# Transformer block with gated linear recurrence, two attention branches and routed experts

A Trainium2 kernel in raw Bass, and a series of changes to it. Each change is traced through the code, then its result is given.

Each engine runs its own instruction stream over one large SBUF tensor, `sb`, and eight PSUM banks, and counting semaphores order every transfer between engines. SyncE streams the weights: three front slots are reused under `w_used`, and six expert slots under `gu_ready` and `down_ready`. TensorE projects the tokens, computes the recurrence in levels and the attention in units, and passes results through two `shared` banks that `shared_ready` and `shared_out` count. ScalarE empties most projection banks and evaluates the table functions, VectorE does most of the arithmetic and empties most `shared` entries, and GpSimd applies the rotary tables and cuts out the routing columns of each expert pair. The experts run as eight pairs per pass, and further passes run when an expert has more tokens than `CAP`.

## The inputs

The reference program's inputs, by name, type and shape:

~~~text
x: float32 [1, 256, 1024]
c: float32 [1, 1024]
ctx: float32 [1, 256, 1024]
c_ctx: float32 [1024]
w_ada: float32 [1, 1024, 6144]
b_ada: float32 [1, 6144]
g_mix: float32 [1, 1024]
g_ffn: float32 [1, 1024]
w_in: float32 [1, 1024, 7936]
na_rpb: float32 [1, 8, 15, 31]
hg_lb_logits: float32 [1, 2, 512]
hg_norm_g: float32 [1, 128]
gqa_qnorm_g: float32 [1, 64]
gqa_knorm_g: float32 [1, 64]
w_branch: float32 [1, 3, 512, 1024]
w_out: float32 [1, 1024, 1024]
w_group_router: float32 [1, 1024, 4]
b_group_router: float32 [1, 4]
w_expert_router: float32 [1, 1024, 16]
b_expert_router: float32 [1, 16]
w_exp_gate: float32 [1, 16, 1024, 512]
w_exp_up: float32 [1, 16, 1024, 512]
w_exp_down: float32 [1, 16, 512, 1024]
g_final: float32 [1024]
~~~

## The kernel

This version passes the check below. Parts that the changes do not touch are left out, as marked.

~~~python
import numpy as np
import concourse.bass as bass
from concourse import mybir
from concourse.alu_op_type import AluOpType as ALU
from contextlib import ExitStack
F32 = mybir.dt.float32
I32 = mybir.dt.int32
I8 = mybir.dt.int8
ACT = mybir.ActivationFunctionType
AX = mybir.AxisListType
P = 128
D = 1024
KD = D // P
L = 256
NT = L // P
GRID = 64
ROWS = L // GRID
WR, WC = 8, 16
HD = 64
NH = 8
HGH = 4
NE = 16
NG = 4
EPG = NE // NG
EH = 512
KH = EH // P
CAP = 64
PAIRS = NE // 2
MAXPASS = L // CAP
EPS = 1e-6
QSCALE = HD ** -0.5
NEG = -1e30
RB = ROWS + 2
ROUTES = NG + NE
FRONT = ["ada0", "ada1", "ada2", "ada3", "ff", "fb", "hq", "hg", "hi", "nk", "nq", "nv", "gq", "gkv"]
FRONT += [f"gate{i}" for i in range(6)] + [f"ada{i}" for i in range(4, 12)]
FRONT += ["br0", "br1", "br2", "out0", "out1"]
FSLOTS = 3
SLOTS = 6
SLOT = 4096
FUSES = len(FRONT) // FSLOTS
assert FUSES * FSLOTS == len(FRONT)
def group_fills(name):
    if name[:3] == "ada":
        n = 1
    elif name in ("ff", "fb", "hi", "nk", "nv"):
        n = 4
    elif name[:2] in ("br",):
        n = 4
    else:
        n = 2
    return [(name, i, "dve" if name[:2] in ("br", "ou") else "act") for i in range(n)]
FILLS = [f for g in FRONT[:28] for f in group_fills(g)]
FILLS += [("row2", i, "act") for i in range(2)] + [("row5", i, "act") for i in range(2)]
FILLS += [f for g in FRONT[28:] for f in group_fills(g)]
PBANKS = 3
def fill_no(name, i=0):
    return [f[:2] for f in FILLS].index((name, i))
def emptied(n):
    who = FILLS[n][2]
    return who, sum(f[2] == who for f in FILLS[:n + 1])
LEVELS = 8
UNITS = [(k, t, h) for k in ("na", "gq") for t in range(NT) for h in range(NH)]
SHARED = [("kc", i) for i in range(4)]
# ... lines 65 to 67 left out
STEPS = len(UNITS) + 3
AT_STEP = 2 * NH * NT // 2 + 5
def step_shared(i):
    out = [("pT", i - 1)] if 1 <= i <= len(UNITS) else []
    if i == AT_STEP:
        out += [("aT", 0), ("aT", 1)]
    return out
SHARED += [f for i in range(STEPS) for f in step_shared(i)]
SHARED += [("cT", 0), ("cT", 1)] + [("fT", i) for i in range(4)] + [("sT", i) for i in range(4)]
def shared_no(name, i=0):
    return SHARED.index((name, i))
FILLER = [n for n, f in enumerate(FILLS) if f[0][:4] == "gate" or (f[0][:3] == "ada" and int(f[0][3:]) >= 4)]
FILLER_AT = {i: [] for i in range(STEPS)}
for _j, _n in enumerate(FILLER):
    FILLER_AT[_j * STEPS // len(FILLER)].append(_n)
GATE_FILLS = fill_no("gate5", 1)
def build(nc, d):
    ctx = ExitStack()
    with ctx:
        TOTAL = 52740
        sb = ctx.enter_context(nc.sbuf_tensor("sb", [P, TOTAL], F32))
        banks = [ctx.enter_context(nc.psum_tensor(f"bank{i}", [P, 512], F32)) for i in range(8)]
# ... lines 90 to 93 left out
        def at(start, *dims):
            n = int(np.prod(dims))
            v = sb[:, start:start + n]
            if len(dims) == 2:
                v = v.rearrange("p (a b) -> p a b", b=dims[1])
            if len(dims) == 3:
                v = v.rearrange("p (a b c) -> p a b c", b=dims[1], c=dims[2])
            return v
# ... lines 102 to 107 left out
        X = at(A0 + 7168, 8, L)
        Y = at(A0 + 9216, 8, L)
        sq = at(A0 + 7168, KD, 512)
        probs = at(A0 + 7168, 2, 512)
        probsT = at(A0 + 8192, 2, 512)
        a_nat = at(A0 + 9216, NT, 512)
        gkv = at(A0 + 11264, 4, 256)
        B0 = A0 + (SLOTS - FSLOTS) * SLOT
        hT = at(B0, KD, 2 * L)
        xn, fT = at(B0, NT, D), at(B0 + 2048, KD, L)
        F0 = B0 + 4096
        T_lat = at(F0, 8, L)
        forget = at(F0, 2, 8, L)
        F_ctx = at(F0 + 2048, 8, L)
        Kc = at(F0 + 4096, 8, L)
        kcn = at(F0 + 6144, 8, L)
        g_sq = at(F0 + 4096, 1536)
        g_rot = at(F0 + 4096, NT, 512)
        k_rot = at(F0 + 5120, NT, 128)
        gates = at(F0 + 2048, 3 * KD, L)
        o_sb, o_tmp = at(F0, 4, L), at(F0 + 1024, 4, L)
        SW = at(F0, NT, NE * CAP)
# ... lines 130 to 135 left out
        QR = at(C0 + 1024, 4, L)
# ... lines 137 to 139 left out
        AT = at(C0 + 4096, 6, 512)
# ... lines 141 to 161 left out
        def keep(n, *dims):
            v = at(pos[0], *dims) if dims else at(pos[0], n)
            pos[0] += n
            assert pos[0] <= TOTAL, pos[0]
            return v
        small = keep(SMALL)
        def sm(name):
            o, dims = SM[name]
            return small[:, o:o + int(np.prod(dims))] if len(dims) == 1 else at(E0 + o, *dims)
# ... lines 171 to 192 left out
        masks = ctx.enter_context(nc.sbuf_tensor("masks", [P, 2 * (LEVELS - 1), P], I8))
        passes = ctx.enter_context(nc.sbuf_tensor("passes", [1, 1], I32))
        def sem(name):
            return ctx.enter_context(nc.semaphore(name))
        x_in = [sem("x_in0"), sem("x_in1")]
        c_in, small_in, bias_in, masks_in, xnat_in, glast_in = [sem(n) for n in (
            "c_in", "small_in", "bias_in", "masks_in", "xnat_in", "glast_in")]
        w_in_ = [sem(f"weights_in{i}") for i in range(SLOTS)]
        w_used = sem("weights_used")
        fill_ready = sem("fill_ready")
        out_by = {"act": sem("fill_out_act"), "dve": sem("fill_out_dve")}
        shared_ready, shared_out = sem("shared_ready"), sem("shared_out")
        consts_ready = sem("consts_ready")
        sq_ready, rms_ready, rms_root, c_ready = sem("sq_ready"), sem("rms_ready"), sem("rms_root"), sem("c_ready")
        h_ready = sem("h_ready")
        lb_in, lb_ready = sem("lb_in"), sem("lb_ready")
        silu_hg = sem("silu_hg")
        kc_ready = sem("kc_ready")
        xy_ready = sem("xy_ready")
        hg_read = sem("hg_read")
        o_sq, o_root, b_ready = sem("o_sq"), sem("o_root"), sem("b_ready")
        g_sum, g_root, g_rec, gqa_ready = sem("g_sum"), sem("g_root"), sem("g_rec"), sem("gqa_ready")
# ... lines 215 to 231 left out
        def wait_emptied(eng, n):
            who, count_ = emptied(n)
            eng.wait_ge(out_by[who], count_)
        def slot_value(s):
            return 16 * FUSES if s < FSLOTS else 0
        @block.sync
        def _(sp):
            for i in range(2):
                sp.dma_start(hT[:, 4 * i:4 * i + 4, :], d["xcT"][:, 4 * i:4 * i + 4, :]).then_inc(x_in[i], 16)
            for n, name in enumerate(FRONT):
                if n >= FSLOTS:
                    sp.wait_ge(w_used, n - FSLOTS + 1)
                cols = SLOT // 2 if name == "gkv" else SLOT
                sp.dma_start(slot[n % FSLOTS][:, 0:cols], d["front_w"][n, :, 0:cols]).then_inc(w_in_[n % FSLOTS], 16)
                if name == "nq":
                    sp.dma_start(na_bias, d["na_bias"]).then_inc(bias_in, 16)
                if name == "gate4":
                    sp.wait_ge(shared_out, shared_no("o", 1) + 1)
                    sp.dma_start(x_nat, d["x_nat"]).then_inc(xnat_in, 16)
            def load(s, row):
                sp.dma_start(slot[s], d["expert_w"][bass.ds(row, 1), :, :].rearrange("a p n -> p (a n)")
                             if not isinstance(row, int) else d["expert_w"][row, :, :]).then_inc(w_in_[s], 16)
            def load_pair(before, j, first=False):
                for q, (s, part) in enumerate(((0, 0), (1, 1), (3, 3), (4, 4), (2, 2), (5, 5))):
                    if first and s < FSLOTS:
                        sp.wait_ge(w_used, len(FRONT) - FSLOTS + s + 1)
                    elif first:
                        sp.wait_ge(shared_out, shared_no("cT", 1) + 1)
                    else:
                        sp.wait_ge(gu_ready if part % 3 < 2 else down_ready, before * 2 + 1 + s // 3)
                    load(s, j * 6 + part)
            load_pair(0, 0, first=True)
            with sp.Fori(0, PAIRS - 1) as j:
                load_pair(j, j + 1)
            sp.wait_ge(passes_ready, 2)
            n_pass = sp.value_load(passes[0:1, 0:1], min_val=1, max_val=MAXPASS)
            with sp.If(n_pass > 1):
                with sp.Fori(0, n_pass - 1) as p:
                    with sp.Fori(0, PAIRS) as j:
                        load_pair(p * PAIRS + j + (PAIRS - 1), j)
            sp.wait_ge(fin_ready, 1)
            for t in range(NT):
                if t:
                    sp.wait_ge(fin_ready, t + 1)
                sp.dma_start(d["out"][t * P:(t + 1) * P, :], yacc[:, t, :]).then_inc(stored, 16)
            sp.wait_ge(stored, 16 * NT)
        @block.gpsimd
        def _(pool):
            steps = [0]
            def link(ins):
                steps[0] += 1
                ins.then_inc(p_step, 1)
                pool.wait_ge(p_step, steps[0])
            pool.wait_ge(small_in, 16)
            for c_, s_, g in ((qcos, qsin, "gqn"), (kcos, ksin, "gkn")):
                gn = sm(g).unsqueeze(1).broadcast_to([P, NT, HD])
                gs = sm(g + "_swapped").unsqueeze(1).broadcast_to([P, NT, HD])
                pool.tensor_tensor(c_, sm("cos"), gn, ALU.mult)
                last = pool.tensor_tensor(s_, sm("sin"), gs, ALU.mult)
            last.then_inc(g_tab, 1)
            pool.wait_ge(g_tab, 1)
            pool.wait_ge(g_rec, 1)
            rq = g_ms[:, 0:16].unsqueeze(2).broadcast_to([P, 16, HD])
# ... lines 295 to 314 left out
            pool.wait_ge(modb_ready, 1)
            pool.wait_ge(shared_out, shared_no("o", 1) + 1)
            for r, m in enumerate((2, 5)):
                if r:
# ... lines 319 to 321 left out
                last.then_inc(diag_ready, 1)
            def cut(n, j, first):
                if not first:
                    pool.wait_ge(gather_ready, n)
                src = S_all[:, :, bass.ds(j * P, P)]
                pool.tensor_copy(S_now, src).then_inc(cut_ready, 1)
                if not first:
                    pool.wait_ge(scat_ready, 4 * n)
                srcT = ST_all[:, bass.ds(j, 1), :].rearrange("p a (t c) -> p (a t) c", t=NT)
                pool.tensor_copy(ST_now, srcT).then_inc(cut_ready, 1)
            pool.wait_ge(slots_ready, 2)
            cut(0, 0, True)
            with pool.Fori(1, PAIRS) as j:
                cut(j, j, False)
            pool.wait_ge(passes_ready, 2)
            n_pass = pool.value_load(passes[0:1, 0:1], min_val=1, max_val=MAXPASS)
            with pool.If(n_pass > 1):
                with pool.Fori(1, n_pass) as p:
                    pool.wait_ge(slots_ready, 2 * p + 2)
                    pool.nop()
                    with pool.Fori(0, PAIRS) as j:
                        cut(p * PAIRS + j, j, False)
            pool.nop()
        @block.scalar
        def _(act):
            act.dma_start(cvec, d["cvec"]).then_inc(c_in, 16)
            act.dma_start(small, d["small_w"]).then_inc(small_in, 16)
            act.dma_start(masks[:, :, :], d["level_masks"]).then_inc(masks_in, 16)
            act.wait_ge(c_in, 16)
            act.activation(cvec, cvec, ACT.Silu).then_inc(c_ready, 1)
            for k in range(KD):
                if k % 4 == 0:
                    act.wait_ge(x_in[k // 4], 16)
                act.activation(sq[:, k, :], hT[:, k, :], ACT.Square).then_inc(sq_ready, 1)
            act.wait_ge(rms_ready, 1)
            act.wait_ge(small_in, 16)
            act.activation(rstd_row, pv_bank[:, :], ACT.Sqrt, bias=sm("eps"), scale=1.0 / D).then_inc(rms_root, 1)
            act.wait_ge(lb_in, 1)
            act.activation(lb_e, lb_e, ACT.Exp).then_inc(lb_ready, 1)
            def fill(n):
                name, i, who = FILLS[n]
                assert who == "act"
                ps = proj[n % PBANKS]
                act.wait_ge(fill_ready, n + 1)
                two = ps[:, :].rearrange("p (a b) -> p a b", a=2)
                done = out_by["act"]
                if name[:3] == "ada":
                    g = int(name[3:])
                    act.activation(mod[:, 4 * g:4 * g + 4, :], ps[:, 0:8].rearrange("p (a b) -> p a b", b=2),
                                   ACT.Copy).then_inc(done, 1)
                elif name in ("ff", "fb"):
                    act.activation(forget[:, :, 4 * (name == "fb") + i, :], two, ACT.Sigmoid).then_inc(done, 1)
                elif name in ("hq", "hg"):
                    raw, sig = (QR, sig_q) if name == "hq" else (bT, sig_g)
                    act.activation(raw[:, 2 * i:2 * i + 2, :], two, ACT.Copy)
                    act.activation(sig[:, 2 * i:2 * i + 2, :], two, ACT.Sigmoid).then_inc(done, 1)
                elif name == "hi":
                    act.activation(v_hg[:, i, :], ps[:, :], ACT.Copy).then_inc(done, 1)
                elif name == "nk":
                    act.activation(na_k[:, i, :], ps[:, :], ACT.Copy).then_inc(done, 1)
                elif name == "nq":
# ... lines 383 to 387 left out
                elif name == "gq":
                    act.activation(gq[:, i, :], ps[:, :], ACT.Copy).then_inc(done, 1)
                elif name == "gkv":
                    act.activation(gkv[:, 2 * i:2 * i + 2, :], two, ACT.Copy).then_inc(done, 1)
                elif name[:4] == "gate":
                    c = 4 * int(name[4:]) + 2 * i
                    if c == 0:
                        act.wait_ge(gqa_ready, 1)
                        act.wait_ge(shared_out, shared_no("s0", 1) + 1)
                    act.activation(gates[:, c:c + 2, :], two, ACT.Copy).then_inc(done, 1)
                elif name in ("row2", "row5"):
                    act.activation((row2 if name == "row2" else row5)[:, 512 * i:512 * i + 512], ps[:, :],
                                   ACT.Copy).then_inc(done, 1)
            for n in range(fill_no("gq", 1) + 1):
                fill(n)
            act.wait_ge(shared_out, shared_no("o", 1) + 1)
            act.activation(o_tmp, o_sb, ACT.Square).then_inc(o_sq, 1)
            for i in range(2):
                act.wait_ge(shared_ready, shared_no("osq", i) + 1)
                act.activation(o_tmp[:, 2 * i:2 * i + 2, :],
                               shared[shared_no("osq", i) % 2][:, :].rearrange("p (a b) -> p a b", a=2),
                               ACT.Sqrt, bias=sm("eps"), scale=1.0 / P).then_inc(o_root, 1)
            fill(fill_no("gkv", 0))
            fill(fill_no("gkv", 1))
            act.wait_ge(g_sum, 1)
            act.activation(g_ms, g_ms, ACT.Sqrt, bias=sm("eps"), scale=1.0 / HD).then_inc(g_root, 1)
            for i in range(STEPS):
                if i < len(UNITS):
# ... lines 416 to 430 left out
                act.wait_ge(x1_ready, 2 * NT - NT + t + 1)
                act.activation(xn[:, t, :], x_nat[:, t, :], ACT.Square, accum_out=stat[:, t:t + 1]).then_inc(x1_sum, 1)
            act.wait_ge(x1_sum, NT)
            act.activation(stat[:, 0:NT], stat[:, 0:NT], ACT.Sqrt, bias=sm("eps"), scale=1.0 / D).then_inc(x1_root, 1)
            act.dma_start(g_last, d["g_last"]).then_inc(glast_in, 16)
            act.wait_ge(gexp_in, 1)
            act.activation(r_eg, r_eg, ACT.Exp).then_inc(gexp_out, 1)
            act.wait_ge(gexp_in, 2)
            act.activation(r_d, r_d, ACT.Exp).then_inc(gexp_out, 1)
            def pair(before, first=False):
                n = before + 1
                for e in range(2):
                    act.wait_ge(gu_ready, 2 * n + e + 1)
                    if not first:
                        act.wait_ge(he_ready, 2 * before + e + 1)
                    act.activation(sl[:, e, :], banks[2 + e][:, 0:KH * CAP], ACT.Silu).then_inc(silu_ready, 1)
                act.wait_ge(down_ready, 2 * n + 2)
                if not first:
                    act.wait_ge(scat_ready, 4 * n)
                for i in range(2):
                    act.activation(y_sb[:, 512 * i:512 * i + 512], banks[4 + i][:, :], ACT.Copy).then_inc(y_out, 1)
            pair(-1, True)
            with act.Fori(0, PAIRS - 1) as j:
                pair(j)
            act.wait_ge(passes_ready, 2)
            n_pass = act.value_load(passes[0:1, 0:1], min_val=1, max_val=MAXPASS)
            with act.If(n_pass > 1):
                with act.Fori(PAIRS - 1, n_pass * PAIRS - 1) as j:
                    pair(j)
            for t in range(NT):
                act.wait_ge(fin_sum, t + 1)
                act.activation(SW[:, t, :], x_nat[:, t, :], ACT.Square, accum_out=stat[:, 2 + t:3 + t]).then_inc(a_step, 1)
            act.wait_ge(a_step, NT)
            act.activation(stat[:, 2:4], stat[:, 2:4], ACT.Sqrt, bias=sm("eps"), scale=1.0 / D).then_inc(fin_root, 1)
        @block.tensor
        def _(pe):
            def take_slot(n):
                pe.wait_ge(w_in_[n % FSLOTS], 16 * (n // FSLOTS + 1))
            def lhs(w, k, c, width=512):
                return w[:, k * width + c:k * width + c + P]
# ... lines 471 to 528 left out
            def take_shared(n):
                if n >= 2:
                    pe.wait_ge(shared_out, n - 1)
                return shared[n % 2]
            def level(v):
                pe.wait_ge(xy_ready, v + 1)
                for q in range(4):
                    dr, t = q // 2, q % 2
                    ps = take_shared(shared_no(f"lev{v}", q))
                    for h in range(HGH):
                        j = dr * 4 + h
                        kk = (X if dr else Y)[:, j, t * P:(t + 1) * P]
                        qq = (QR[:, h] if v == 0 else (Y if dr else X)[:, j])[:, t * P:(t + 1) * P]
                        ins = pe.matmul(ps[:, h * P:(h + 1) * P], kk, qq, start=True, stop=True)
                    ins.then_inc(shared_ready, 1)
            def across():
                pe.wait_ge(xy_ready, LEVELS + 1)
                for dr in range(2):
                    ps = take_shared(shared_no("lev8", dr))
                    for h in range(HGH):
                        kk = (X if dr else Y)[:, dr * 4 + h, dr * P:(dr + 1) * P]
                        qq = (Y if dr else X)[:, dr * 4 + h, (1 - dr) * P:(2 - dr) * P]
                        ins = pe.matmul(ps[:, h * P:(h + 1) * P], kk, qq, start=True, stop=True)
                    ins.then_inc(shared_ready, 1)
            def ctx_keys():
                pe.wait_ge(kc_ready, 1)
                for q in range(4):
                    dr, t = q // 2, q % 2
                    ps = take_shared(shared_no("kc", q))
                    for h in range(HGH):
                        ins = pe.transpose(ps[:, h * P:(h + 1) * P], Kc[:, dr * 4 + h, t * P:(t + 1) * P], ident)
                    ins.then_inc(shared_ready, 1)
            def ctx_state():
                pe.wait_ge(shared_out, shared_no("kc", 3) + 1)
                wait_emptied(pe, fill_no("hi", 3))
                for dr in range(2):
                    ps = take_shared(shared_no("s0", dr))
                    for h in range(HGH):
                        for t in range(NT):
                            ins = pe.matmul(ps[:, h * P:(h + 1) * P], kc_tile(dr, t, h), v_hg[:, NT + t, h * P:(h + 1) * P],
                                            start=(t == 0), stop=(t == NT - 1))
                    ins.then_inc(shared_ready, 1)
            def kc_tile(dr, t, h):
                o = F0 + 6144 + ((dr * 2 + t) * HGH + h) * P
                return sb[:, o:o + P]
            def outputs():
                pe.wait_ge(xy_ready, LEVELS + 2)
                pe.wait_ge(shared_out, shared_no("lev8", 1) + 1)
                for i in range(2):
                    ps = take_shared(shared_no("o", i))
# ... lines 579 to 590 left out
            def square_sums():
                pe.wait_ge(o_sq, 1)
                for i in range(2):
                    ps = take_shared(shared_no("osq", i))
                    pe.matmul(ps[:, :], ones, o_tmp[:, 2 * i:2 * i + 2, :].rearrange("p a b -> p (a b)"),
                              start=True, stop=True).then_inc(shared_ready, 1)
            def turn_gqa():
                pe.wait_ge(gqa_ready, 1)
# ... lines 599 to 609 left out
            def scores(u):
# ... lines 611 to 615 left out
                else:
                    if u == 2 * NH:
                        pe.wait_ge(shared_out, shared_no("gkT") + 1)
                    b, q, k = (h // 4) * HD, gqT[:, h % 4, :], gkT
                pe.matmul(score[u % 2][:, :], q[b:b + HD, t * P:(t + 1) * P], k[b:b + HD, :],
                          start=True, stop=True).then_inc(scores_ready, 1)
            def turn_probs(u):
                pe.wait_ge(exp_ready, u + 1)
                ps = take_shared(shared_no("pT", u))
                for c in range(4):
                    ins = pe.transpose(ps[:, c * P:(c + 1) * P], probs[:, u % 2, c * P:(c + 1) * P], ident)
                ins.then_inc(shared_ready, 1)
            def values(u):
                kind, t, h = UNITS[u]
                pe.wait_ge(shared_out, shared_no("pT", u) + 1)
                if u >= NH and h == 0:
                    pe.wait_ge(pv_out, u // NH)
                for c in range(4):
                    v = na_v[:, c, h * HD:(h + 1) * HD] if kind == "na" else \
                        gkv[:, c, P + (h // 4) * HD:P + (h // 4 + 1) * HD]
                    ins = pe.matmul(pv_bank[:, h * HD:(h + 1) * HD], probsT[:, u % 2, c * P:(c + 1) * P], v,
                                    start=(c == 0), stop=(c == 3))
                ins.then_inc(pv_ready, 1)
            def turn_branch(name, src, k_out):
                pe.wait_ge(pv_out, k_out)
                for i in range(2):
                    ps = take_shared(shared_no(name, i))
                    for c in range(2):
                        for t in range(NT):
                            ins = pe.transpose(ps[:, c * L + t * P:c * L + (t + 1) * P],
                                               src[:, t, (2 * i + c) * P:(2 * i + c + 1) * P], ident)
                    ins.then_inc(shared_ready, 1)
# ... lines 648 to 706 left out
            for q in range(4):
# ... lines 708 to 714 left out
                ins.then_inc(shared_ready, 1)
            pe.wait_ge(shared_out, shared_no("fT", 3) + 1)
            pe.wait_ge(pv_out, 4)
            for t in range(NT):
# ... lines 719 to 726 left out
            pe.matmul(pv_bank[:, 96:112], ones, member[:, 0, :], start=True, stop=False)
            pe.matmul(pv_bank[:, 96:112], ones, member[:, 1, :], start=False, stop=True).then_inc(pos_ready, 1)
            def turn_slots(p):
                for q in range(4):
                    n = p * 4 + q
                    if q == 0:
                        pe.wait_ge(slots_ready, p * 2 + 1)
                    if isinstance(p, int) and q < 2:
                        take_shared(shared_no("sT", q))
                    else:
                        pe.wait_ge(shared_out, shared_no("sT") + n - 1)
                    ps = shared[(shared_no("sT") + q) % 2]
                    for c in range(4):
# ... lines 740 to 753 left out
            def weights(n, s):
                pe.wait_ge(w_in_[s], slot_value(s) + 16 * (n + 1))
            def gate_up(before, e, first=False):
                n = before + 1
                if e == 0:
# ... lines 759 to 761 left out
                if not first:
                    pe.wait_ge(he_ready, 2 * before + e + 1)
                for g in range(2):
                    for c in range(KH):
# ... lines 766 to 769 left out
                ins.then_inc(gu_ready, 1)
            def down(n, e, first=False):
                weights(n, 3 * e + 2)
                pe.wait_ge(he_ready, 2 * n + e + 1)
                if e == 0 and not first:
                    pe.wait_ge(y_out, 2 * n)
                for i in range(2):
                    for k in range(KH):
                        ins = pe.matmul(banks[4 + i][e * CAP:(e + 1) * CAP, :], he[:, e, k * CAP:(k + 1) * CAP],
                                        slot[3 * e + 2][:, k * D + i * 512:k * D + (i + 1) * 512],
                                        start=(k == 0), stop=(k == KH - 1))
                ins.then_inc(down_ready, 1)
            def scatter(n):
                pe.wait_ge(y_out, 2 * n + 2)
                pe.wait_ge(cut_ready, 2 * n + 2)
                for q in range(4):
# ... lines 786 to 790 left out
                    pe.matmul(banks[6 + i][:, :], ST_now[:, t, :], y_sb[:, i * 512:(i + 1) * 512],
                              start=True, stop=True).then_inc(scat_ready, 1)
            def one_pass(p):
                turn_slots(p)
                n0 = p * PAIRS
                first = isinstance(p, int)
                if first:
                    pe.wait_ge(pos_ready, 1)
                gather(n0)
                gate_up(n0 - 1, 0, first)
                gate_up(n0 - 1, 1, first)
                gather(n0 + 1)
                down(n0, 0, first)
                down(n0, 1, first)
                with pe.Fori(0, PAIRS - 2) as j:
                    before = n0 + j
                    gate_up(before, 0)
                    scatter(before)
                    gate_up(before, 1)
                    gather(before + 2)
                    down(before + 1, 0)
                    down(before + 1, 1)
                before = n0 + PAIRS - 2
                gate_up(before, 0)
                scatter(before)
                gate_up(before, 1)
                down(before + 1, 0)
                down(before + 1, 1)
                scatter(before + 1)
# ... lines 820 to 827 left out
        def _(dve):
            steps = [0]
            def link(ins):
                steps[0] += 1
                ins.then_inc(v_step, 1)
                dve.wait_ge(v_step, steps[0])
# ... lines 834 to 889 left out
            dve.wait_ge(out_by["act"], emptied(fill_no("hg", 1))[1])
            dve.tensor_tensor(bT, bT, sig_g, ALU.mult).then_inc(silu_hg, 1)
            def shared_wait(n):
                dve.wait_ge(shared_ready, n + 1)
                return shared[n % 2]
            def shared_copy(n, dst):
                dve.tensor_copy(dst, shared_wait(n)[:, :]).then_inc(shared_out, 1)
            for q in range(4):
                o = F0 + 6144 + q * 512
                shared_copy(shared_no("kc", q), sb[:, o:o + 512])
            def products(v):
                for q in range(4):
                    dr, t = q // 2, q % 2
                    n = shared_no(f"lev{v}", q)
                    ps = shared_wait(n)[:, :].rearrange("p (h t) -> p h t", h=HGH)
                    dst = AT[:, dr * 3 + t, :].rearrange("p (h t) -> p h t", h=HGH)
                    if v == 0:
                        m = ident.unsqueeze(1).broadcast_to([P, HGH, P])
                        dve.tensor_tensor(dst, ps, m, ALU.mult).then_inc(shared_out, 1)
                    else:
                        m = masks[:, dr * (LEVELS - 1) + v - 1, :].unsqueeze(1).broadcast_to([P, HGH, P])
                        dve.wait_ge(shared_out, n - 3)
                        dve.copy_predicated(dst, m, ps).then_inc(shared_out, 1)
            def join(v):
                m = 1 << (v - 1)
                t_ = T_of[v - 1]
                pairs = t_.rearrange("p (b s) -> p b s", s=2)
                xv = at(A0 + 7168, 2048).rearrange("p (b s m) -> p b s m", s=2, m=m)
                yv = at(A0 + 9216, 2048).rearrange("p (b s m) -> p b s m", s=2, m=m)
                nb = 2048 // (2 * m)
                left = pairs[:, :, 0:1].broadcast_to([P, nb, m])
                right = pairs[:, :, 1:2].broadcast_to([P, nb, m])
                dve.tensor_tensor(xv[:, :, 1, :], xv[:, :, 1, :], left, ALU.mult)
                ins = dve.tensor_tensor(yv[:, :, 0, :], yv[:, :, 0, :], right, ALU.mult)
                if v < LEVELS:
                    ins.then_inc(xy_ready, 1)
                    dve.tensor_tensor(T_of[v], pairs[:, :, 0], pairs[:, :, 1], ALU.mult).then_inc(v_step, 1)
                    steps[0] += 1
                else:
                    ins.then_inc(xy_ready, 1)
            T_of = [at(F0, 2048)]
            for v in range(1, LEVELS):
                size = 2048 >> v
                T_of.append(at(C0 if v % 2 else F0, size))
            T_of.append(at(C0, 2048 >> LEVELS))
            dve.wait_ge(masks_in, 16)
            products(0)
            for v in range(1, LEVELS):
                products(v)
                dve.wait_ge(v_step, steps[0])
                dve.wait_ge(xy_ready, v + 1)
                join(v)
            for q in range(2):
                shared_copy(shared_no("s0", q), S0[:, 4 * q:4 * q + 4, :].rearrange("p a b -> p (a b)"))
            for dr in range(2):
                shared_copy(shared_no("lev8", dr), AT[:, dr * 3 + 2, :])
            dve.wait_ge(v_step, steps[0])
            dve.wait_ge(xy_ready, LEVELS + 1)
            join(LEVELS)
            for q in range(2):
                shared_copy(shared_no("o", q), o_sb[:, 2 * q:2 * q + 2, :].rearrange("p a b -> p (a b)"))
            for i in range(2):
                dve.wait_ge(o_root, i + 1)
                dve.reciprocal(o_tmp[:, 2 * i:2 * i + 2, :], o_tmp[:, 2 * i:2 * i + 2, :]).then_inc(shared_out, 1)
            dve.wait_ge(shared_out, shared_no("osq", 1) + 1)
            link(dve.tensor_tensor(o_sb, o_sb, o_tmp, ALU.mult))
            dve.scalar_tensor_tensor(out=bT, in0=o_sb, scalar=sm("hg_g"), in1=bT, op0=ALU.mult, op1=ALU.mult)\
               .then_inc(b_ready, 1)
            dve.wait_ge(out_by["act"], emptied(fill_no("gkv", 1))[1])
            dve.tensor_tensor(g_sq[:, 0:1024], gq.rearrange("p t n -> p (t n)"), gq.rearrange("p t n -> p (t n)"), ALU.mult)
            gkk = gkv[:, :, 0:P]
            link(dve.tensor_tensor(g_sq[:, 1024:1536].rearrange("p (a b) -> p a b", b=P), gkk, gkk, ALU.mult))
            dve.tensor_reduce(g_ms, g_sq.rearrange("p (a b) -> p a b", b=HD), AX.X, ALU.add).then_inc(g_sum, 1)
            dve.wait_ge(g_root, 1)
            link(dve.reciprocal(g_ms, g_ms))
            dve.tensor_scalar(g_ms[:, 0:16], g_ms[:, 0:16], QSCALE, None, ALU.mult).then_inc(g_rec, 1)
            for q in range(2):
                shared_copy(shared_no("gqT", q), gqT[:, 2 * q:2 * q + 2, :].rearrange("p a b -> p (a b)"))
            shared_copy(shared_no("gkT"), gkT)
            def maximum(u):
                kind, t, h = UNITS[u]
                dve.wait_ge(scores_ready, u + 1)
                s = score[u % 2]
                if kind == "na":
                    if u == 0:
                        dve.wait_ge(bias_in, 16)
                    i0 = 2 - 2 * t
                    link(dve.tensor_tensor(s[:, 0:L], s[:, 0:L], na_bias[:, h, i0 * GRID:(i0 + ROWS) * GRID], ALU.add))
                dve.tensor_reduce(nmax[:, u:u + 1], s[:, :], AX.X, ALU.max, negate=True).then_inc(max_ready, 1)
            def attention_out(k):
                dve.wait_ge(exp_ready, (k + 1) * NH)
                link(dve.reciprocal(psum_[:, k * NH:(k + 1) * NH], psum_[:, k * NH:(k + 1) * NH]))
                dve.wait_ge(pv_ready, (k + 1) * NH)
                dst = (a_nat if k < 2 else c_nat)[:, k % 2, :].rearrange("p (h c) -> p h c", c=HD)
                dve.tensor_tensor(dst, pv_bank[:, :].rearrange("p (h c) -> p h c", c=HD),
                                  psum_[:, k * NH:(k + 1) * NH].unsqueeze(2).broadcast_to([P, NH, HD]),
                                  ALU.mult).then_inc(pv_out, 1)
# ... lines 987 to 1004 left out
            link(dve.tensor_scalar(A_ffn, mod[:, 32:40, 0], 1.0, None, ALU.add))
            dve.tensor_tensor(A_ffn, A_ffn, sm("g_ffn"), ALU.mult).then_inc(modb_ready, 1)
            dve_out = out_by["dve"]
            for n in range(fill_no("br0"), fill_no("out0")):
# ... lines 1009 to 1035 left out
            for q in range(4):
                n = shared_no("fT", q)
                ps = shared_wait(n)
                for c in range(2):
                    k = 2 * q + c
                    ins = dve.tensor_scalar(fT[:, k, :], ps[:, c * L:(c + 1) * L], A_ffn[:, k:k + 1],
                                            mod[:, 3 * KD + k, 0:1], ALU.mult, ALU.add)
                ins.then_inc(shared_out, 1)
            def wide(v, n):
                return v.unsqueeze(2).broadcast_to([P, NT, n])
            def first_best(dst, x, best, weight, tmp, tmp_max, n):
                link(dve.tensor_tensor(tmp, x, wide(best, n), ALU.is_equal))
                link(dve.tensor_tensor(tmp, tmp, weight.unsqueeze(1).broadcast_to([P, NT, n]), ALU.mult))
                link(dve.tensor_reduce(tmp_max, tmp, AX.X, ALU.max))
                link(dve.tensor_tensor(dst, tmp, wide(tmp_max, n), ALU.is_equal))
# ... lines 1051 to 1100 left out
            def link_now():
                dve.drain()
            build_slots(0).then_inc(slots_ready, 1)
            dve.memset(yacc, 0.0)
            for q in range(4):
# ... lines 1106 to 1108 left out
            def spread(v):
                return v.unsqueeze(2).broadcast_to([P, 4, P])
            def modulate(n):
                dve.wait_ge(gather_ready, n + 1)
                if not isinstance(n, int) or n:
                    dve.wait_ge(gu_ready, 2 * n)
                for i in range(2):
                    ps = banks[i][:, :].rearrange("p (a b) -> p a b", b=P)
                    dve.tensor_tensor(h_sb[:, 4 * i:4 * i + 4, :], ps, spread(A_ffn[:, 4 * i:4 * i + 4]), ALU.mult)
                dve.drain()
                for i in range(2):
                    hh = h_sb[:, 4 * i:4 * i + 4, :]
                    dve.tensor_tensor(hh, hh, spread(mod[:, 3 * KD + 4 * i:3 * KD + 4 * i + 4, 0]), ALU.add)\
                       .then_inc(h_out, 1)
            def gated(before, e, first=False):
                n = before + 1
                dve.wait_ge(silu_ready, 2 * n + e + 1)
                if not first:
                    dve.wait_ge(down_ready, 2 * before + e + 1)
                dve.tensor_tensor(he[:, e, :], sl[:, e, :], banks[2 + e][:, KH * CAP:2 * KH * CAP], ALU.mult)\
                   .then_inc(he_ready, 1)
            def scattered(n):
                for q in range(4):
                    t, i = q // 2, q % 2
                    dve.wait_ge(scat_ready, 4 * n + q + 1)
                    y = yacc[:, t, 512 * i:512 * i + 512]
                    dve.tensor_tensor(y, y, banks[6 + i][:, :], ALU.add).then_inc(scat_out, 1)
            def one_pass(p):
                n0 = p * PAIRS
                first = isinstance(p, int)
                modulate(n0)
                gated(n0 - 1, 0, first)
                gated(n0 - 1, 1, first)
                modulate(n0 + 1)
                with dve.Fori(0, PAIRS - 2) as j:
                    before = n0 + j
                    gated(before, 0)
                    scattered(before)
                    gated(before, 1)
                    modulate(before + 2)
                before = n0 + PAIRS - 2
                gated(before, 0)
                scattered(before)
                gated(before, 1)
                scattered(before + 1)
            dve.wait_ge(shared_out, shared_no("sT", 3) + 1)
            dve.sem_inc(slots_ready, 1)
            one_pass(0)
            n_pass = dve.value_load(passes[0:1, 0:1], min_val=1, max_val=MAXPASS)
            with dve.If(n_pass > 1):
                with dve.Fori(1, n_pass) as p:
                    dve.tensor_scalar(posm, posm, -float(CAP), None, ALU.add)
                    dve.drain()
                    build_slots(p).then_inc(slots_ready, 1)
                    for q in range(4):
                        dve.wait_ge(shared_ready, shared_no("sT") + p * 4 + q + 1)
                        dst = ST_all[:, 2 * q:2 * q + 2, :].rearrange("p a b -> p (a b)")
                        dve.tensor_copy(dst, shared[(shared_no("sT") + q) % 2][:, :]).then_inc(shared_out, 1)
                    dve.drain()
                    dve.sem_inc(slots_ready, 1)
# ... lines 1169 to 1180 left out
SM = {}
SMALL = 0
# ... lines 1183 to 1188 left out
def columns(v):
    return v.reshape(-1, P).T
def shape_constants():
# ... lines 1192 to 1201 left out
    return {
        "ident": np.eye(P, dtype=f), "ones": np.ones((P, P), f),
        "below": (i[:, None] < i[None, :]).astype(f),
        "iota": np.tile(np.arange(CAP, dtype=f), (P, 1)),
        "eps": np.full((P, 1), EPS, f),
        "limits": np.tile(np.arange(1, MAXPASS, dtype=f) * CAP, (P, 1)),
        "rank": np.tile(rank, (P, 1)), "cos": cos.astype(f), "sin": sin.astype(f),
    }
def level_masks():
    i = np.arange(P)
    out = np.zeros((P, 2 * (LEVELS - 1), P), np.int8)
    for v in range(LEVELS - 1):
        m = 1 << v
        same = (i[:, None] // (2 * m)) == (i[None, :] // (2 * m))
        right = (i // m) % 2 == 1
        out[:, v, :] = same & ~right[:, None] & right[None, :]
        out[:, LEVELS - 1 + v, :] = same & right[:, None] & ~right[None, :]
    return out
def bias_layout(rpb):
    col = np.arange(GRID)
# ... lines 1222 to 1231 left out
def weight_slots(w, width=512):
    k, n = w.shape
    s = w.reshape(k // P, P, n // width, width).transpose(2, 1, 0, 3)
    return s.reshape(n // width, P, -1)
def kernel(**inputs):
# ... lines 1237 to 1239 left out
    x, ctx_ = a["x"][0], a["ctx"][0]
    xc = np.concatenate([x, ctx_], axis=0)
    w_in = a["w_in"][0]
    part = {}
    at_ = 0
    for name, n in (("nq", 512), ("nk", 512), ("nv", 512), ("hq", 512), ("ff", 512), ("fb", 512), ("hi", 512),
                    ("hg", 512), ("gq", 512), ("gkv", 256), ("gate", 3 * D)):
        part[name] = w_in[:, at_:at_ + n]
        at_ += n
    part["gq"] = part["gq"].reshape(D, 2, NH // 2, HD).transpose(0, 2, 1, 3).reshape(D, NH * HD)
    ada = weight_slots(a["w_ada"][0])
    gate = weight_slots(part["gate"])
    front = []
    for name in FRONT:
        if name[:3] == "ada":
            s = ada[int(name[3:])]
        elif name[:4] == "gate":
            s = gate[int(name[4:])]
        elif name == "gkv":
# ... lines 1259 to 1272 left out
    def swapped(g):
        return g.reshape(2, 2, HD // 4)[:, ::-1].reshape(HD)
    small.update({
        "b_ada": columns(a["b_ada"][0]), "g_mix": columns(a["g_mix"][0]), "g_ffn": columns(a["g_ffn"][0]),
        "lb": columns(a["hg_lb_logits"][0].reshape(-1)), "hg_g": columns(a["hg_norm_g"][0]),
        "gqn": np.tile(a["gqa_qnorm_g"][0], (P, 1)), "gqn_swapped": np.tile(swapped(a["gqa_qnorm_g"][0]), (P, 1)),
        "gkn": np.tile(a["gqa_knorm_g"][0], (P, 1)), "gkn_swapped": np.tile(swapped(a["gqa_knorm_g"][0]), (P, 1)),
        "router_b": np.tile(np.concatenate([a["b_group_router"][0], a["b_expert_router"][0]]), (P, 1)),
# ... lines 1281 to 1283 left out
    arrays = {
# ... lines 1285 to 1291 left out
        "g_last": np.tile(a["g_final"], (P, 1)),
# ... lines 1293 to 1295 left out
    d = {n: nc.dram_tensor(n, v.shape, mybir.dt.from_np(v.dtype), kind="ExternalInput").ap() for n, v in arrays.items()}
    d["out"] = nc.dram_tensor("out", (L, D), F32, kind="ExternalOutput").ap()
# ... lines 1298 to 1301 left out
~~~

## The check

Each version is built for the chip and then run in the instruction-level simulator with its race detector on. The run must end, and the outputs must be finite and agree with the reference within bounds. A version can fail by a data race (a PSUM bank conflict among them), a semaphore race, a deadlock, NaN or inf, wrong values, a read of memory that it has not written, or a refusal by the build. The simulator fills memory that was never written with NaN and refuses most reads of bytes that still belong to an earlier tile.

## Change 1, to the kernel above

~~~diff
--- before.py
+++ after.py
@@ -948,13 +948,6 @@
             join(LEVELS)
             for q in range(2):
                 shared_copy(shared_no("o", q), o_sb[:, 2 * q:2 * q + 2, :].rearrange("p a b -> p (a b)"))
-            for i in range(2):
-                dve.wait_ge(o_root, i + 1)
-                dve.reciprocal(o_tmp[:, 2 * i:2 * i + 2, :], o_tmp[:, 2 * i:2 * i + 2, :]).then_inc(shared_out, 1)
-            dve.wait_ge(shared_out, shared_no("osq", 1) + 1)
-            link(dve.tensor_tensor(o_sb, o_sb, o_tmp, ALU.mult))
-            dve.scalar_tensor_tensor(out=bT, in0=o_sb, scalar=sm("hg_g"), in1=bT, op0=ALU.mult, op1=ALU.mult)\
-               .then_inc(b_ready, 1)
             dve.wait_ge(out_by["act"], emptied(fill_no("gkv", 1))[1])
             dve.tensor_tensor(g_sq[:, 0:1024], gq.rearrange("p t n -> p (t n)"), gq.rearrange("p t n -> p (t n)"), ALU.mult)
             gkk = gkv[:, :, 0:P]
@@ -963,6 +956,13 @@
             dve.wait_ge(g_root, 1)
             link(dve.reciprocal(g_ms, g_ms))
             dve.tensor_scalar(g_ms[:, 0:16], g_ms[:, 0:16], QSCALE, None, ALU.mult).then_inc(g_rec, 1)
+            for i in range(2):
+                dve.wait_ge(o_root, i + 1)
+                dve.reciprocal(o_tmp[:, 2 * i:2 * i + 2, :], o_tmp[:, 2 * i:2 * i + 2, :]).then_inc(shared_out, 1)
+            dve.wait_ge(shared_out, shared_no("osq", 1) + 1)
+            link(dve.tensor_tensor(o_sb, o_sb, o_tmp, ALU.mult))
+            dve.scalar_tensor_tensor(out=bT, in0=o_sb, scalar=sm("hg_g"), in1=bT, op0=ALU.mult, op1=ALU.mult)\
+               .then_inc(b_ready, 1)
             for q in range(2):
                 shared_copy(shared_no("gqT", q), gqT[:, 2 * q:2 * q + 2, :].rearrange("p a b -> p (a b)"))
             shared_copy(shared_no("gkT"), gkT)
@@ -1120,11 +1120,10 @@
                     hh = h_sb[:, 4 * i:4 * i + 4, :]
                     dve.tensor_tensor(hh, hh, spread(mod[:, 3 * KD + 4 * i:3 * KD + 4 * i + 4, 0]), ALU.add)\
                        .then_inc(h_out, 1)
-            def gated(before, e, first=False):
-                n = before + 1
+            def gated(n, e, first=False):
                 dve.wait_ge(silu_ready, 2 * n + e + 1)
                 if not first:
-                    dve.wait_ge(down_ready, 2 * before + e + 1)
+                    dve.wait_ge(down_ready, 2 * n + e - 1)
                 dve.tensor_tensor(he[:, e, :], sl[:, e, :], banks[2 + e][:, KH * CAP:2 * KH * CAP], ALU.mult)\
                    .then_inc(he_ready, 1)
             def scattered(n):
@@ -1137,20 +1136,20 @@
                 n0 = p * PAIRS
                 first = isinstance(p, int)
                 modulate(n0)
-                gated(n0 - 1, 0, first)
-                gated(n0 - 1, 1, first)
+                gated(n0, 0, first)
+                gated(n0, 1, first)
                 modulate(n0 + 1)
-                with dve.Fori(0, PAIRS - 2) as j:
-                    before = n0 + j
-                    gated(before, 0)
-                    scattered(before)
-                    gated(before, 1)
-                    modulate(before + 2)
-                before = n0 + PAIRS - 2
-                gated(before, 0)
-                scattered(before)
-                gated(before, 1)
-                scattered(before + 1)
+                with dve.Fori(1, PAIRS - 1) as j:
+                    n = n0 + j
+                    gated(n, 0)
+                    scattered(n - 1)
+                    gated(n, 1)
+                    modulate(n + 1)
+                n = n0 + PAIRS - 1
+                gated(n, 0)
+                scattered(n - 1)
+                gated(n, 1)
+                scattered(n)
             dve.wait_ge(shared_out, shared_no("sT", 3) + 1)
             dve.sem_inc(slots_ready, 1)
             one_pass(0)
~~~

The change moves the VectorE block that normalises `o_sb` and updates `bT` behind the `g_ms` statistics, and makes `gated` take the pair's own number. Two things are to be checked: whether the `gkv` fills and `g_root` can arrive before the `shared_out` increments of the moved reciprocals, and whether every `gated` call still waits for the same `silu_ready` and `down_ready` counts.

ScalarE's stream runs the `o_tmp` Square, two `osq` Sqrts raising `o_root`, `fill(fill_no("gkv", 0))`, `fill(fill_no("gkv", 1))`, then the `g_ms` Sqrt. For the `osq` banks, `take_shared` waits for the entry two places back, an `o` copy that VectorE makes ahead of the moved point. The `gkv` fills wait on `fill_ready`, and `g_root` follows `g_sum`.

The next shared entries, `gqT`, are copied after `g_rec` in both orders, and `turn_gqa` opens on `gqa_ready`. VectorE therefore reaches `g_rec` with the reciprocals pending, and both `o_root` increments stand earlier in ScalarE's stream. The reciprocals still add their two `shared_out` counts before the `gqT` copies. `g_sq` starts at `F0 + 4096`, clear of `o_sb` and `o_tmp`, which end at `F0 + 2048`.

In `gated`, `2 * before + e + 1` with `before` equal to `n - 1` is `2 * n + e - 1`. The first calls pass `n0`; the loop's `j` from 1 to 6 gives pairs `n0 + 1` to `n0 + 6`, with `scattered` one behind and `modulate` one ahead; the tail is `n0 + 7`. Every call keeps its counts.

Verdict: it passes the check.

Result: the version passed the check.

## Change 2, to the kernel above

This one passes the check and is taken as given; a later change starts from it.

~~~diff
--- before.py
+++ after.py
@@ -202,7 +202,7 @@
         fill_ready = sem("fill_ready")
         out_by = {"act": sem("fill_out_act"), "dve": sem("fill_out_dve")}
         shared_ready, shared_out = sem("shared_ready"), sem("shared_out")
-        consts_ready = sem("consts_ready")
+        masks_ready = sem("masks_ready")
         sq_ready, rms_ready, rms_root, c_ready = sem("sq_ready"), sem("rms_ready"), sem("rms_root"), sem("c_ready")
         h_ready = sem("h_ready")
         lb_in, lb_ready = sem("lb_in"), sem("lb_ready")
~~~

## Change 3, on top of change 2

~~~diff
--- before.py
+++ after.py
@@ -117,6 +117,7 @@
         xn, fT = at(B0, NT, D), at(B0 + 2048, KD, L)
         F0 = B0 + 4096
         T_lat = at(F0, 8, L)
+        masks_wide = at(F0, 2 * (LEVELS - 1), P)
         forget = at(F0, 2, 8, L)
         F_ctx = at(F0 + 2048, 8, L)
         Kc = at(F0 + 4096, 8, L)
@@ -282,6 +283,8 @@
                 steps[0] += 1
                 ins.then_inc(p_step, 1)
                 pool.wait_ge(p_step, steps[0])
+            pool.wait_ge(masks_in, 16)
+            pool.tensor_copy(masks[:, :, :], masks_wide).then_inc(masks_ready, 1)
             pool.wait_ge(small_in, 16)
             for c_, s_, g in ((qcos, qsin, "gqn"), (kcos, ksin, "gkn")):
                 gn = sm(g).unsqueeze(1).broadcast_to([P, NT, HD])
@@ -337,16 +340,15 @@
             n_pass = pool.value_load(passes[0:1, 0:1], min_val=1, max_val=MAXPASS)
             with pool.If(n_pass > 1):
                 with pool.Fori(1, n_pass) as p:
-                    pool.wait_ge(slots_ready, 2 * p + 2)
-                    pool.nop()
                     with pool.Fori(0, PAIRS) as j:
+                        pool.wait_ge(slots_ready, 2 * p + 2)
                         cut(p * PAIRS + j, j, False)
             pool.nop()
         @block.scalar
         def _(act):
             act.dma_start(cvec, d["cvec"]).then_inc(c_in, 16)
             act.dma_start(small, d["small_w"]).then_inc(small_in, 16)
-            act.dma_start(masks[:, :, :], d["level_masks"]).then_inc(masks_in, 16)
+            act.dma_start(masks_wide, d["level_masks"]).then_inc(masks_in, 16)
             act.wait_ge(c_in, 16)
             act.activation(cvec, cvec, ACT.Silu).then_inc(c_ready, 1)
             for k in range(KD):
@@ -370,6 +372,8 @@
                     act.activation(mod[:, 4 * g:4 * g + 4, :], ps[:, 0:8].rearrange("p (a b) -> p a b", b=2),
                                    ACT.Copy).then_inc(done, 1)
                 elif name in ("ff", "fb"):
+                    if (name, i) == ("ff", 0):
+                        act.wait_ge(masks_ready, 1)
                     act.activation(forget[:, :, 4 * (name == "fb") + i, :], two, ACT.Sigmoid).then_inc(done, 1)
                 elif name in ("hq", "hg"):
                     raw, sig = (QR, sig_q) if name == "hq" else (bT, sig_g)
@@ -932,7 +936,7 @@
                 size = 2048 >> v
                 T_of.append(at(C0 if v % 2 else F0, size))
             T_of.append(at(C0, 2048 >> LEVELS))
-            dve.wait_ge(masks_in, 16)
+            dve.wait_ge(masks_ready, 1)
             products(0)
             for v in range(1, LEVELS):
                 products(v)
@@ -1209,7 +1213,7 @@
     }
 def level_masks():
     i = np.arange(P)
-    out = np.zeros((P, 2 * (LEVELS - 1), P), np.int8)
+    out = np.zeros((P, 2 * (LEVELS - 1), P), np.float32)
     for v in range(LEVELS - 1):
         m = 1 << v
         same = (i[:, None] // (2 * m)) == (i[None, :] // (2 * m))
~~~

The change loads the level masks as float32 into `masks_wide` at `F0`, has GpSimd convert them into `masks`, and moves the `slots_ready` wait into the inner loop, dropping the `nop`. Two things are to be checked: whether nothing else writes `masks_wide`'s bytes until `masks_ready` is raised, and whether GpSimd's later-pass loop still holds each `cut` until `slots_ready` reaches `2 * p + 2`.

`masks_wide` is 14 × 128 = 1792 floats from `F0`; `hT` ends where `F0` begins. ScalarE issues the load before its first wait, as float32 to float32, and GpSimd copies only after `pool.wait_ge(masks_in, 16)`, the full count. `forget` covers the same bytes. ScalarE's fills 0 to 3 are `ada` and write `mod`; fill 4 is `ff` 0, the first into `forget`, and it now stands behind `act.wait_ge(masks_ready, 1)`. Later `forget` fills follow it on ScalarE. VectorE's joins, whose `T_of[0]` is also at `F0`, follow its own `masks_ready` wait. The increment comes from the copy itself, so every such write is ordered behind its read.

In the later passes VectorE raises `slots_ready` by two: one on `build_slots(p)`, one after the four `ST_all` copies and a drain. That gives `2 * p + 2` when both tables stand. The inner wait precedes each `cut`, so `j` = 0 cannot read early; for `j` = 1 to 7 the count already holds and never falls. All eight cuts of a pass remain behind its tables.

Verdict: it passes the check.

Result: the version passed the check.

## Change 4, on top of change 3

~~~diff
--- before.py
+++ after.py
@@ -372,8 +372,6 @@
                     act.activation(mod[:, 4 * g:4 * g + 4, :], ps[:, 0:8].rearrange("p (a b) -> p a b", b=2),
                                    ACT.Copy).then_inc(done, 1)
                 elif name in ("ff", "fb"):
-                    if (name, i) == ("ff", 0):
-                        act.wait_ge(masks_ready, 1)
                     act.activation(forget[:, :, 4 * (name == "fb") + i, :], two, ACT.Sigmoid).then_inc(done, 1)
                 elif name in ("hq", "hg"):
                     raw, sig = (QR, sig_q) if name == "hq" else (bT, sig_g)
~~~

The change removes ScalarE's wait on `masks_ready` before the first Sigmoid write into `forget`. Two things are to be checked: whether another semaphore chain orders GpSimd's read of `masks_wide` before ScalarE writes `forget` over the same bytes at `F0`, and whether the load counted by `masks_in` has landed in those bytes before that write.

`masks_wide` occupies 1792 floats from `F0`, and `forget` begins at `F0` too. For `ff` 0 the Sigmoid writes `forget[:, :, 0, :]`: 256 floats at `F0` and 256 at `F0 + 2048`. The first run lies inside the bytes that GpSimd's `pool.tensor_copy(masks[:, :, :], masks_wide)` reads. `ff` 0 is fill 4, so ScalarE's wait before it is `fill_ready` at 5, counted by PE's projections. The copy raises `masks_ready`, and the wait left on it is VectorE's before `products(0)`. VectorE gets there only after `emptied(fill_no("hg", 1))`, 16 ScalarE fills, of which `ff` 0 is the fifth. That chain runs from the write to the wait, so it cannot place the copy before the write.

ScalarE issued the mask load, but `masks_in` is waited for by GpSimd. The Trainium skill's DMA page says that only the full completion count shows the data has landed, so the load is unordered against `ff` 0 as well. GpSimd's read follows the load and is meant to be the last access to these bytes before the Sigmoid, and nothing orders the two: a write racing the copy's read.

Verdict: it fails with a data race.

Result: the version failed with a data race.

~~~text
RaceCondition: Single-core race (core 0)
WRITE(sb) without proper synchronization with prior op READ(sb) which is Pool instruction #5, but this WRITE is only synchronized with Pool instructions through #4.
Prior Instruction I-293 :  PL TensorCopy wait:S[masks_in]>=16 out=[dt.int8@masks_set:[[1792, 128], [1, 1792]]] in=[dt.float32@sb_set+28672:[[52740, 128], [1, 1792]]]  update:S[masks_ready]++1
Current Instruction I-476 : ACT Activation wait:S[fill_ready]>=5 out=[dt.float32@sb_set+28672:[[52740, 128], [2048, 2], [1, 256]]] in=[dt.float32@bank1_set:[[512, 128], [1, 512]], 0, 1, 0] func=ActivationFunctionType.Sigmoid  update:S[fill_out_act]++1
~~~
